# A change to a kernel

A Trainium2 kernel in Tile. Each change is traced through the code before it is run; then its result is given, and at the end why.

## The inputs

From the reference program:

~~~python
D_MODEL = 1024
BATCH = 1
SEQ = 256
DEPTH = 2
GRID_W = 64
CTX_LEN = 256
CHUNK = 128
EPS = 1e-6
ROPE_THETA = 10000.0
N_MOD = 9
A_WIDTH = D_MODEL // 2
A_GROUPS = 8
A_GROUP_DIM = A_WIDTH // A_GROUPS
ATT_HEADS = 8
ATT_KV_HEADS = 2
ATT_GROUP = ATT_HEADS // ATT_KV_HEADS
ATT_HEAD_DIM = (D_MODEL // 2) // ATT_HEADS
ATT_Q = ATT_HEADS * ATT_HEAD_DIM
ATT_KV = ATT_KV_HEADS * ATT_HEAD_DIM
EVEN_IN = 2 * A_WIDTH + ATT_Q + 2 * ATT_KV
EVEN_CAT = A_WIDTH + ATT_Q
ML_HEADS = 8
ML_QK_DIM = (D_MODEL // 2) // ML_HEADS
ML_V_DIM = D_MODEL // ML_HEADS
ML_QK = ML_HEADS * ML_QK_DIM
ML_V = ML_HEADS * ML_V_DIM
CONV_WIDTH = 3
ODD_IN = 2 * ML_QK + 2 * ML_V + 4 * ML_HEADS
FFN_HIDDEN = ((8 * D_MODEL // 3 + 127) // 128) * 128
N_EVEN = (DEPTH + 1) // 2
N_ODD = DEPTH // 2
kernel_name = "hybrid_gmlp_gqa_mlstm_dit_trunk"
_drawn_inputs = setup_inputs
def setup_inputs(seed: int = 0) -> dict:
    key = jax.random.key(seed)
    ks = jax.random.split(key, 24)
    def nrm(k, shape, scale=1.0):
        return jax.random.normal(k, shape, jnp.float32) * scale
    d, f = D_MODEL, FFN_HIDDEN
    gi = nrm(ks[18], (N_ODD, 2, ML_HEADS), 0.1)
    gf = jnp.linspace(3.0, 6.0, ML_HEADS, dtype=jnp.float32) + nrm(ks[19], (N_ODD, 2, ML_HEADS), 0.1)
    ml_gate_b = jnp.stack([gi[:, 0], gf[:, 0], gi[:, 1], gf[:, 1]], axis=1).reshape(N_ODD, 4 * ML_HEADS)
    return {
        "x": nrm(ks[0], (BATCH, SEQ, d)),
        "c": nrm(ks[1], (BATCH, d)),
        "ctx": nrm(ks[2], (BATCH, CTX_LEN, d)),
        "c_ctx": nrm(ks[3], (d,)),
        "mod_w": nrm(ks[4], (DEPTH, d, N_MOD * d), 0.5 * d ** -0.5),
        "mod_b": nrm(ks[5], (DEPTH, N_MOD * d), 0.1),
        "norm_g": 1.0 + nrm(ks[6], (DEPTH, 3, d), 0.1),
        "ffn_w13": nrm(ks[7], (DEPTH, 2, d, 2 * f), d ** -0.5),
        "ffn_w2": nrm(ks[8], (DEPTH, 2, f, d), f ** -0.5),
        "ab_w_in": nrm(ks[9], (N_EVEN, d, EVEN_IN), d ** -0.5),
        "ab_gate_norm_g": 1.0 + nrm(ks[10], (N_EVEN, A_WIDTH), 0.1),
        "ab_spatial_w": nrm(ks[11], (N_EVEN, A_GROUPS, CHUNK, CHUNK), CHUNK ** -0.5),
        "ab_spatial_b": 1.0 + nrm(ks[12], (N_EVEN, A_GROUPS, CHUNK), 0.1),
        "ab_q_norm_g": 1.0 + nrm(ks[13], (N_EVEN, ATT_HEAD_DIM), 0.1),
        "ab_k_norm_g": 1.0 + nrm(ks[14], (N_EVEN, ATT_HEAD_DIM), 0.1),
        "ab_w_out": nrm(ks[15], (N_EVEN, EVEN_CAT, d), EVEN_CAT ** -0.5),
        "ml_w_in": nrm(ks[16], (N_ODD, d, ODD_IN), d ** -0.5),
        "ml_conv_w": nrm(ks[17], (N_ODD, CONV_WIDTH, 2 * ML_QK), CONV_WIDTH ** -0.5),
        "ml_gate_b": ml_gate_b,
        "ml_out_norm_g": 1.0 + nrm(ks[20], (N_ODD, ML_V), 0.1),
        "ml_w_out": nrm(ks[21], (N_ODD, ML_V, d), ML_V ** -0.5),
        "final_norm_g": 1.0 + nrm(ks[22], (d,), 0.1),
    }
def setup_inputs(seed=0):
    import zlib
    import numpy as np
    out = dict(_drawn_inputs(seed))
    spreads = {}
    factors = {'ab_gate_norm_g': 3.298,
     'ab_spatial_b': 3.44,
     'ab_q_norm_g': 8.0,
     'ab_k_norm_g': 8.0,
     'ml_out_norm_g': 3.347}
    for name, (base, spread) in spreads.items():
        noise = np.random.default_rng([zlib.crc32(name.encode()), seed]).standard_normal(out[name].shape)
        drawn = base * np.exp(spread * noise) if base else spread * noise
        out[name] = jnp.asarray(drawn.astype(out[name].dtype))
    for name, factor in factors.items():
        out[name] = (out[name] * factor).astype(out[name].dtype)
    return out
~~~

## The kernel

This version passes the check below. Parts that the changes do not touch are left out, as marked.

~~~python
from contextlib import ExitStack
import concourse.bass as bass
import concourse.tile as tile
from concourse import mybir
from concourse.masks import make_identity
from concourse._compat import with_exitstack
F32 = mybir.dt.float32
F32R = mybir.dt.float32r
AF = mybir.ActivationFunctionType
ALU = mybir.AluOpType
AX = mybir.AxisListType
PSUM = bass.MemoryType.PSUM
P = 128
D = 1024
KD = D // P
T = 512
HT = 256
FH = 2816
KF = FH // P
# ... lines 20 to 32 stand in the diff
CHUNKS = ((0, 12), (12, 22))
MAXG = 12
POKES = (1, 3)
# ... lines 36 to 39 left out
def tile_trunk(
# ... lines 41 to 46 left out
    mod_w: bass.AP,
# ... lines 48 to 66 left out
):
# ... lines 68 to 72 left out
    const = ctx.enter_context(tc.tile_pool(name="const", bufs=1))
    zp = ctx.enter_context(tc.tile_pool(name="zp", bufs=1))
    rawp = ctx.enter_context(tc.tile_pool(name="rawp", bufs=4))
    whp = ctx.enter_context(tc.tile_pool(name="whp", bufs=NWH))
    tmp = ctx.enter_context(tc.tile_pool(name="tmp", bufs=2))
# ... lines 78 to 83 left out
    def wraw(src, k0, nk, c0, ncol, p=None):
        raw = (p or rawp).tile([P, 2048], F32, tag="raw", name="raw", bufs=7 if p else 4)
        v = raw[:, : nk * ncol].rearrange("p (k c) -> p k c", c=ncol)
        nc.sync.dma_start(
            out=v,
            in_=src[k0 * P : (k0 + nk) * P, c0 : c0 + ncol].rearrange("(k p) c -> p k c", p=P),
        )
        return v
# ... lines 92 to 99 left out
        pe.matmul(ps, ah, bh, start=start, stop=False)
        pe.matmul(ps, ah, bl, start=False, stop=False)
        pe.matmul(ps, al, bh, start=False, stop=stop)
# ... lines 103 to 118 left out
    xin = xstack.enter_context(tc.tile_pool(name="xin", bufs=4))
# ... lines 120 to 125 left out
    def load_mod(k):
        raw = xin.tile([P, KD, 2, P], F32, tag="raw", name="mod0", bufs=7)
        for v in range(2):
            nc.sync.dma_start(
                out=raw[:, :, v],
                in_=mod_w[0][:, v * D + k * P : v * D + (k + 1) * P].rearrange("(k p) c -> p k c", p=P),
            )
        return raw
# ... lines 134 to 143 left out
    brs = []
    for l in range(2):
        br = xin.tile([72, P], F32, tag="brows", name="brows", bufs=2)
# ... lines 147 to 154 stand in the diff
        act.activation(sq, xt, AF.Square, accum_out=stat[:, t : t + 1])
        for g in range(2):
            pt = bank("xT_ps")
# ... lines 158 to 164 left out
    def silu_c():
        ps = abank("c_ps")
        tr(ps[:, :16], crow, 16)
        act.activation(s_st[:, :, SOFF], ps[:, 0:8], AF.Silu)
        act.activation(s_st[:, :, SOFF + 1], ps[:, 8:16], AF.Silu)
    cols = const.tile([P, 84], F32, name="cols")
# ... lines 171 to 174 left out
    modb = const.tile([P, 2, 72], F32, name="modb")
    def columns():
        ps = abank("cols_ps")
# ... lines 178 to 182 left out
    modT = [const.tile([P, 72, 2], F32, name=f"modT{l}") for l in range(2)]
    def mod_round(k, raw):
        ps = abank("mod_ps")
        for i in range(4):
            for j in range(4):
# ... lines 188 to 194 stand in the diff
                    tile_position=(0, 32 * j),
                )
        return ps
    def mod_out(k, ps):
        sb = xin.tile([P, P], F32, tag="mod_sb", name="mod_sb", bufs=1)
        act.copy(sb, ps[:, :P])
        pt = abank("modT_ps")
        tr(pt[:, :P], sb)
        part = tmp.tile([P, 2, 2], F32, tag="mod_part", name="mod_part")
        pv = pt[:, :P].rearrange("p (k v c) -> p k v c", k=2, v=2)[:, :, :, 0:2]
# ... lines 205 to 249 stand in the diff
            tr(pt[:, v * P : (v + 1) * P], sb[:, v * P : (v + 1) * P])
        for v in range(nv):
            dve.tensor_tensor(
                modT[l][:, o, v].rearrange("p (i j) -> p i j", j=4),
                pt[:, v * P : (v + 1) * P].rearrange("p (j i) -> p i j", j=4)[:, :n],
# ... lines 255 to 287 stand in the diff
            modT[l][:, o].rearrange("p (m b) v -> p m b v", b=4),
            red.rearrange("p b (m v) -> p m b v", v=2),
# ... lines 290 to 320 stand in the diff
    def stats_from(acc, half):
        part, last = acc["sum"], acc["last"][half]
        st = abank("st_ps")
        for t in range(2):
            c0 = half * HT + t * P
            pe.matmul(st[:, t : t + 1], part[:, c0 : c0 + P], ones[:, 0:1], start=True, stop=False)
            pe.matmul(st[:, t : t + 1], last[:, t * P : (t + 1) * P], ones[:, 0:1], start=False, stop=True)
        return st[:, 0:2]
    pend = []
    def poke():
        if pend:
            pend.pop(0)()
    def settle():
        while pend:
            poke()
    def rstd(ssq):
        rs = tmp.tile([P, 2], F32, tag="rs", name="rs")
        rstd_of(rs, ssq, 1.0 / D)
        return rs
    def spread(rs):
        bc = abank("bc_ps")
        for t in range(2):
            dg = tmp.tile([P, P], F32, tag="diag", name="diag")
# ... lines 344 to 346 left out
    def norm_z(l, i, half, bc, A, ks, z):
        B = mvec(l, 3 * i)
        sl = slice(half * HT, (half + 1) * HT)
# ... lines 350 to 366 left out
    def norm_A(A, l, i, ks):
        n = ks.stop - ks.start
        nv = 1 if (l, 2 * (3 * i + 1)) >= LATROUND else 2
# ... lines 370 to 382 left out
        for half in range(2):
# ... lines 384 to 400 left out
            sq = tmp.tile([P, T], F32, tag="sil", name="sq", bufs=NSIL)
# ... lines 402 to 404 left out
            sq = tmp.tile([P, HT], F32, tag="sil", name="sqlast", bufs=NSIL)
            act.activation(sq[:, :n], hT[:, d, c0 : c0 + n], AF.Square)
            acc["last"][c0 // HT] = sq
    def new_acc():
        return {"sum": tmp.tile([P, T], F32, tag="acc", name="acc", bufs=1), "last": {}}
    class Next:
        def __init__(self, l, i, halves=2):
# ... lines 412 to 431 left out
        def half(self, acc, half):
# ... lines 433 to 445 left out
    class Final:
# ... lines 447 to 449 left out
        def feature(self, d):
            if self.hg is None:
# ... lines 452 to 454 left out
        def turn(self, hf):
# ... lines 456 to 460 left out
        def finish(self, acc):
            rs = rstd(stats_from(acc, 0))
            self.turn(1)
            for hf in range(2):
                for t in range(2):
                    o = self.ot[:, hf * 2 + t, :512]
                    if t == 0:
                        act.activation(o, self.ps[hf, t], AF.Copy, scale=rs[:, t : t + 1])
# ... lines 469 to 484 stand in the diff
                sil = tmp.tile([P, T], F32, tag="sil", name="sil", bufs=NSIL)
                act.activation(sil[:, :N], pg[:, :N], AF.Silu)
                dve.tensor_tensor(sil[:, :N], sil[:, :N], pu[:, :N], op=ALU.mult)
                act.copy(hh[:, f], sil[:, :N])
                dve.tensor_tensor(hl[:, f], sil[:, :N], hh[:, f].bitcast(F32), op=ALU.subtract)
            def hidden_raw(f, pg, pu):
                col = hp.tile([P, 2], F32, tag="col", name="col", bufs=2)
                gu = hp.tile([P, 2, HT], F32, tag="gu", name="gu", bufs=2)
                for n, ps in enumerate((pg, pu)):
                    dve.tensor_copy(col[:, n : n + 1], ps[:, HT : HT + 1])
                    dve.tensor_tensor(gu[:, n], ps[:, :HT], raw.bc, op=ALU.mult)
                sil = tmp.tile([P, T], F32, tag="sil", name="sil", bufs=NSIL)
                act.activation(sil[:, :HT], gu[:, 0], AF.Silu, bias=col[:, 0:1])
                dve.scalar_tensor_tensor(sil[:, :HT], gu[:, 1], col[:, 1:2], sil[:, :HT], op0=ALU.add, op1=ALU.mult)
                act.copy(hh[:, f], sil[:, :HT])
                dve.tensor_tensor(hl[:, f], sil[:, :HT], hh[:, f].bitcast(F32), op=ALU.subtract)
            for cc in range(KF // 2):
                if cc == 0 and first is not None:
                    for j in range(2):
                        hidden(j, first[0][2 * j], first[0][2 * j + 1])
                    continue
                if cc == 1 and first is not None:
# ... lines 507 to 511 left out
                if cc == 0:
# ... lines 513 to 528 left out
                    for n, (c0, c1) in enumerate(parts):
# ... lines 530 to 532 left out
                        if n == len(parts) - 1:
                            settle()
                        for a, k in order:
                            if a == 0 and k in POKES:
                                poke()
                            mm3(
                                pss[a][:, c0:c1], ws[a][0][:, k], ws[a][1][:, k],
                                z[0][:, k, c0:c1], z[1][:, k, c0:c1], k == 0, k == KD - 1,
# ... lines 541 to 543 left out
                else:
                    for j in range(2):
                        if cc == 1 and j == 0 and first is not None:
                            continue
                        pss = []
                        for r in (rg, ru):
                            wh, wl = wsplit(r[:, :, j * P : (j + 1) * P], KD, P)
                            ps = abank("ps") if raw is not None and cc == 1 else bank()
                            for k in range(KD):
# ... lines 553 to 559 stand in the diff
                last = dp == KD // 2 - 1
                for half, (c0, c1) in enumerate([(0, HT), (HT, T)] if last and N == T else [(0, N)]):
                    pss = [bank() for _ in range(2)]
                    for k0, nk in ((0, 8), (8, 7), (15, 7)):
                        if final is not None and last and k0 == 15:
                            final.turn(0)
                        r = wraw(w2[l, i], k0, nk, dp * 256, 256)
                        for j in range(2):
                            wh, wl = wsplit(r[:, :, j * P : (j + 1) * P], nk, P)
                            for k in range(nk):
                                kk = k0 + k
                                if half == 1 and j == 0 and kk in (2, 6):
                                    poke()
                                mm3(
# ... lines 574 to 584 stand in the diff
                            final.feature(dp * 2 + j)
                    if last and nxt is not None:
# ... lines 587 to 603 stand in the diff
            lat, ctx = slice(0, HT), slice(HT, T)
            lo4, hi4 = slice(0, 4), slice(4, 8)
            B = {"B11": (lo4, lat), "B21": (hi4, lat), "B22": (hi4, ctx), "T1": (lo4, ctx)}
            mov = {n: (z[0][:, ks, ts], z[1][:, ks, ts]) for n, (ks, ts) in B.items()}
            for n in ("T2", "T3", "T4"):
                mov[n] = tuple(hp.tile([P, 4, HT], F32R, name=f"{n}{p}") for p in "hl")
# ... lines 610 to 613 left out
            def z_sum(t, n, ts):
                for m, ks in enumerate((lo4, hi4)):
                    dve.tensor_tensor(t[:, 4 * m : 4 * m + 4], z[0][:, ks, ts].bitcast(F32), z[1][:, ks, ts].bitcast(F32), op=ALU.add)
            def z_tile(name):
                zf[name] = rawp.tile([P, KD, HT], F32, tag="raw", name=name, bufs=4)
                return zf[name]
            def combos():
# ... lines 621 to 624 left out
                dve.tensor_tensor(b22, b22, b11, op=ALU.add)
# ... lines 626 to 637 left out
            def src(cc, u, kh):
                c0 = (1 - u) * FH + cc * 256
                return W[kh * 512 : (kh + 1) * 512, c0 : c0 + 256].rearrange("(k p) c -> p k c", p=P)
            def half_tile(t, n):
                return t[:, n * 1024 : (n + 1) * 1024].rearrange("p (k c) -> p k c", c=256)
            class Pair:
                def __init__(self, cc):
                    self.cc = cc
                    self.w = {}
                    r = rawp.tile([P, 2048], F32, tag="raw", name="rsum", bufs=4)
                    self.raw = {"S3": half_tile(r, 0), "S1": half_tile(r, 1)}
# ... lines 649 to 655 stand in the diff
                def split(self, n):
                    raw = self.raw
                    if n == "S1":
                        dve.tensor_tensor(raw["S1"], raw["S1"], raw["g2"], op=ALU.add)
                    if n == "S2":
                        dve.tensor_tensor(raw["S3"], raw["a1"], raw["S1"], op=ALU.add)
                        dve.tensor_tensor(raw["a1"], raw["S3"], raw["g2"], op=ALU.add)
                    if n == "S4":
                        dve.tensor_tensor(raw["a1"], raw["a1"], raw["a2"], op=ALU.add)
                    self.w[n] = wsplit(raw["a1" if n in ("S2", "S4") else n], 4, 256)
            def product(ps, w, m, fresh):
                wh, wl = w
                mh, ml = mov[m]
                for j in range(2):
                    cs = slice(j * P, (j + 1) * P)
                    o = ps[:, j * HT : (j + 1) * HT]
                    for k in range(4):
                        for n, (a, b) in enumerate(((wh, mh), (wh, ml), (wl, mh))):
                            pe.matmul(
# ... lines 675 to 679 left out
                                skip_group_check=True,
                            )
            def store(f, n, h, ts):
                h3 = h.rearrange("p (j t) -> p j t", j=n)
# ... lines 684 to 698 stand in the diff
                def plain_up():
                    product(a, w["a2"], "B21", True)
# ... lines 701 to 703 left out
                    d = abank("pd")
                    product(d, w["S4"], "B22", True)
# ... lines 706 to 712 stand in the diff
                    nx.plain()
                if early:
                    pr.split("S3")
# ... lines 716 to 722 stand in the diff
                elif not early:
                    plain_up()
                dve.tensor_tensor(u3, u3, c, op=ALU.add)
                act.activation(u3, u3, AF.Silu, scale=-1.0)
                if not early:
                    pr.split("S4")
                product(b, w["g2"], "T4", False)
                sl = tmp.tile([P, T], F32, tag="sil", name="sl", bufs=NSIL)
                act.activation(sl, b, AF.Silu, scale=-1.0)
                if nx:
                    nx.split("a2")
                dve.tensor_tensor(s1, s1, a, op=ALU.add)
                if early:
                    dve.tensor_tensor(u2, u2, d, op=ALU.add)
                else:
                    product(c, w["S4"], "B22", False)
                dve.tensor_tensor(s1, s1, sl, op=ALU.mult)
                store(f, 2, s1, lat)
                if nx:
                    nx.split("S2")
                dve.tensor_tensor(u2, u2, c, op=ALU.add)
                dve.tensor_tensor(u2, u2, u3, op=ALU.mult)
                store(f, 2, u2, ctx)
            def hidden(f, pg, pu):
                sil = sil_tile("sil")
# ... lines 748 to 761 left out
            if first is not None:
# ... lines 763 to 765 left out
                cc = 2
                for n, ts in (("zlat", lat), ("zctx", ctx)):
                    z_sum(z_tile(n), n, ts)
                pr = Pair(cc)
# ... lines 770 to 775 left out
            else:
# ... lines 777 to 779 left out
                cc = 1
                z_sum(z_tile("zlat"), "zlat", lat)
                zctx[0] = z_tile("zctx")
                pr = Pair(cc)
                for n, ts in enumerate((lat, ctx)):
# ... lines 785 to 787 left out
                    if n == 1:
# ... lines 789 to 791 left out
                        pr.plain()
# ... lines 793 to 796 left out
                for n in ("a1", "a2", "S2", "S4"):
                    pr.split(n)
# ... lines 799 to 802 left out
            gate = tmp.tile([P, KD, 2], F32, tag="gate", name="gate")
            for ch, (f0, f1) in enumerate(CHUNKS):
                open_pair(pr)
                while cc * 2 < f1:
                    nx = Pair(cc + 1) if (cc + 1) * 2 < f1 else None
                    pair_products(pr, nx, cc * 2 - f0, ahead.pop())
                    ahead.append(False)
                    pr = nx
# ... lines 811 to 826 stand in the diff
                                "(k p) c -> p k c", p=P
                            ),
                        )
                        return wsplit(v, n, 256)
                    pss = [bank() for _ in range(2)]
                    kept = {}
                    for half, ts in enumerate((lat, ctx) if last else (slice(0, T),)):
                        for k0, n in blocks:
                            if k0 not in kept:
                                kept[k0] = load_block(k0, n)
                            wh, wl = kept[k0]
                            for j in range(2):
                                cs = slice(j * P, (j + 1) * P)
                                for k in range(n):
                                    kk = k0 + k
                                    if half == 1 and j == 0 and kk in (2, 6):
                                        poke()
                                    mm3(
# ... lines 845 to 860 stand in the diff
                        if ch == 0 and dp == 0:
                            late.append(finish)
                        else:
                            finish()
# ... lines 865 to 870 stand in the diff
    def fm_weights(src, c0):
        r = wraw(src, 0, KD, c0, 256)
        return [wsplit(r[:, :, j * P : (j + 1) * P], KD, P) for j in range(2)]
    def fm_body(ws, z, N, consume, between=None):
        for j in range(2):
            wh, wl = ws[j]
            ps = bank()
            for k in range(KD):
                mm3(ps[:, :N], wh[:, k], wl[:, k], z[0][:, k, :N], z[1][:, k, :N], k == 0, k == KD - 1)
                if k == 3 and N == T:
                    yield
                if k == 3 and between is not None:
                    between()
            consume(j, ps[:, :N])
            yield
    def tm_weights(src, c0):
        r = wraw(src, 0, KD, c0, 256)
        return [wsplit(r[:, 4 * s : 4 * s + 4, :], 4, 256) for s in range(2)]
    def tm_tile(ws, t, z, consume, between=None):
        ps = bank()
        o = ps[:, :256]
        sl = slice(t * P, (t + 1) * P)
# ... lines 893 to 907 left out
        for n, (_, body) in enumerate(chunks):
# ... lines 909 to 912 left out
    def out_proj(load, korder, zh, zl, N, gate, nxt):
        acc = new_acc()
# ... lines 915 to 947 left out
    def even_mixer(l, z, em, nxt):
# ... lines 949 to 1014 left out
        def k_transpose(t):
# ... lines 1016 to 1018 left out
            sl = slice(t * P, (t + 1) * P)
# ... lines 1020 to 1051 left out
        for n, _ in enumerate(tm_body(wkv, z, use_kv)):
# ... lines 1053 to 1066 left out
            wr = tmp.tile([P, T], F32, tag="sil", name="wr", bufs=NSIL).rearrange("p (g s) -> p g s", g=4)
# ... lines 1068 to 1075 left out
            w = tmp.tile([P, T], F32, tag="sil", name="gl", bufs=NSIL)[:, :n]
# ... lines 1077 to 1110 left out
            at = tmp.tile([P, T], F32, tag="sil", name="at", bufs=NSIL)
# ... lines 1112 to 1136 left out
        def att_score(n):
# ... lines 1138 to 1155 left out
            for w in range(2):
                dve.tensor_reduce(mx[:, w : w + 1], scs[w][:, :nk], axis=AX.X, op=ALU.max)
                rq = rsq[:, t, 4 * w + p : 4 * w + p + 1]
                dve.scalar_tensor_tensor(mx[:, w : w + 1], mx[:, w : w + 1], -1.0, rq, op0=ALU.mult, op1=ALU.mult)
                pr = em.tile([P, 512], F32, tag="pr", name="pr", bufs=4)
# ... lines 1161 to 1179 left out
        def att_value(n):
# ... lines 1181 to 1194 left out
            if p == 3:
                pv3 = pv.rearrange("p (i t) -> p i t", i=4)
                sl = slice(t * P, (t + 1) * P)
                act.copy(cath[:, 4:8, sl], pv3)
                dve.tensor_tensor(catl[:, 4:8, sl], pv3, cath[:, 4:8, sl].bitcast(F32), op=ALU.subtract)
        g = gmlp()
        next(g, None)
        k_transpose(2)
        next(g, None)
        k_transpose(3)
        att_score(0)
        next(g, None)
        att_score(1)
        def wout(dp):
            raw = rawp.tile([P, 2048], F32, tag="raw", name="raw")
            v = raw.rearrange("p (k c) -> p k c", c=256)
            cs = slice(dp * 256, (dp + 1) * 256)
            nc.sync.dma_start(out=v[:, 0:4], in_=ab_w_out[0, 0:512, cs].rearrange("(k p) c -> p k c", p=P))
            for w in range(2):
                nc.sync.dma_start(
                    out=v[64 * w : 64 * w + 64, 4:8],
# ... lines 1216 to 1227 stand in the diff
                if og_ is None:
                    og_ = out_proj(wout, [0, 1, 4, 5, 6, 7, 2, 3], cath, catl, T, mvec(l, 5), nxt)
                next(og_)
# ... lines 1231 to 1233 left out
        att_value(15)
        for _ in og_:
            pass
# ... lines 1237 to 1242 stand in the diff
            act.activation(y[:, :N], ps, AF.Copy, scale=convw[:, 1, j : j + 1])
            y3 = y[:, :N].rearrange("p (s t) -> p s t", t=HT)
            p3 = ps.rearrange("p (s t) -> p s t", t=HT)
            dve.scalar_tensor_tensor(
                y3[:, :, 1:HT], p3[:, :, 0 : HT - 1], convw[:, 0, j : j + 1], y3[:, :, 1:HT], op0=ALU.mult, op1=ALU.add
            )
            dve.scalar_tensor_tensor(
                y3[:, :, 0 : HT - 1], p3[:, :, 1:HT], convw[:, 2, j : j + 1], y3[:, :, 0 : HT - 1], op0=ALU.mult, op1=ALU.add
            )
            act.activation(dst, y[:, :N], AF.Silu)
        qT = om.tile([P, 4, HT], F32, name="qT")
        wq = [fm_weights(W, cq * 256) for cq in range(2)]
        for cq in range(2):
            for _ in fm_body(wq[cq], z, HT, lambda j, ps: conv_silu(cq * 2 + j, ps, HT, qT[:, cq * 2 + j]), poke):
# ... lines 1257 to 1259 left out
        gw = rawp.tile([P, 2048], F32, tag="raw", name="gw")
# ... lines 1261 to 1264 left out
        for gi, r0 in ((0, 0), (2, 32), (1, 64), (3, 96)):
# ... lines 1266 to 1280 left out
        for q in range(2):
            qr = slice(64 * q, 64 * q + 64)
            dve.tensor_copy(selh[qr], ident[qr, qr])
            for d in range(2):
                c0 = 64 * q + 32 * d
# ... lines 1286 to 1301 left out
        LI = om.tile([64, T], F32, tag="gt", name="LI", bufs=7)
# ... lines 1303 to 1319 left out
        cc = LI
        dve.tensor_tensor(cc, LI, bcum, op=ALU.subtract)
# ... lines 1322 to 1410 left out
        def states(p):
# ... lines 1412 to 1415 left out
            for n in range(3):
                for d in range(2):
                    t = seq[d][n]
                    c0 = 64 + 32 * d + 2 * p
# ... lines 1420 to 1461 left out
        def weights(h):
            p, w = h // 2, h % 2
            hp = slice(64 * w, 64 * w + 64)
# ... lines 1465 to 1490 left out
        def combine(h):
            p, w = h // 2, h % 2
            hp = slice(64 * w, 64 * w + 64)
            hs = om.tile([P, 2, ML_V], F32, tag="hs", name="hs", bufs=3)
            ss = om.tile([P, 2], F32, tag="ss", name="ss", bufs=3)
            for t in range(2):
# ... lines 1497 to 1512 left out
                dve.scalar_tensor_tensor(hs[:, t], nd3[:, 1, 0:ML_V], dn[:, 1:2], hs[:, t], op0=ALU.mult, op1=ALU.add)
# ... lines 1514 to 1528 left out
        ran = [0]
        def run(n):
            for _ in range(n):
# ... lines 1532 to 1538 stand in the diff
        run(4)
        states(0)
        weights(0)
        run(4)
        og_ = out_proj(lambda dp: wraw(ml_w_out[0], 0, KD, dp * 256, 256), list(range(KD)), rh, rl, HT, mvec(l, 5), nxt)
        for h in range(8):
# ... lines 1545 to 1553 left out
            for _ in range(OUT_STEPS.get(h, 0)):
                next(og_)
            if h > 0:
                readout(h - 1)
        for _ in range(OUT_STEPS[8]):
            next(og_)
        readout(7)
        for _ in og_:
# ... lines 1562 to 1578 left out
    wraws = [rawp.tile([P, 2048], F32, tag="raw", name="raw0", bufs=4).rearrange("p (k c) -> p k c", c=256) for _ in wcol]
    first = [bank() for _ in range(4)] + [abank() for _ in range(2)]
# ... lines 1581 to 1596 left out
    def mod_part(k):
# ... lines 1598 to 1605 left out
        for half in range(2):
            norm_z(0, 0, half, bcs[half], A, range(k, k + 1), z)
# ... lines 1608 to 1619 left out
            step(a, kk)
    for i in (2, 3):
        load_w(i, slice(0, KD), slice(P, 256))
# ... lines 1623 to 1644 stand in the diff
        odd_mixer(1, z, om, nxt)
    ffn(1, 1, nxt.z, HT, [(0, HT)], None, raw=nxt, final=Final())
ML_V = 128
def _rope_tables():
    import numpy as np
    axis = HD // 2
    inv = (10000.0 ** (-np.arange(0, axis, 2, dtype=np.float32) / np.float32(axis))).astype(np.float32)
# ... lines 1652 to 1655 left out
    tab[:, 0] = np.concatenate([np.cos(ar), np.cos(ar), np.cos(ac), np.cos(ac)], axis=1)
    tab[:, 1] = np.concatenate([-np.sin(ar), np.sin(ar), -np.sin(ac), np.sin(ac)], axis=1)
    return tab
_INS = [
    "x", "c", "ctx", "c_ctx", "mod_w", "mod_b", "norm_g", "ffn_w13", "ffn_w2",
# ... lines 1661 to 1684 left out
~~~

## The check

Each version is built for the chip and then run in the instruction-level simulator with its race detector on. The run must end, and the outputs must be finite and agree with the reference within bounds. A version can fail by a data race, a semaphore race, a deadlock, NaN or inf, wrong values, a read of memory that it has not written, or a refusal by the build. The simulator fills memory that was never written with NaN and refuses most reads of bytes that still belong to an earlier tile. Tile gives a tile its slot at its first write; tiles of one tag take their slots in the order in which the code first writes them, while other ready work may be reordered; a deadlock over slots is found when the kernel is built. The race detector takes semaphore waits and drains, with what follows from them, as order. Queue order serves between TensorE's matmuls and transposes, except in the row-tile case below; on another engine it does not order a compute instruction's write after an earlier compute instruction's read, whatever the distance. It also counts as data races, when nothing orders them, two engines on one PSUM bank and 32-partition quadrant, reads included; two matmuls from different row tiles of one tiling mode into one bank and quadrant; and two Pool instructions in which different Q7 cores both read or both write the same 16 partitions, the cores being counted from each operand's start partition. A wait on an engine's compute instruction covers its earlier compute instructions. Most reads of SBUF or PSUM bytes last written under another tensor's name are refused, padding included.

## Change 1, to the kernel above

~~~diff
--- before.py
+++ after.py
@@ -20,13 +20,18 @@
 EPS = 1e-6
 HD = 64
 LEAD = 60
-GROUPED = 400
-FILL = ((2.6, 2.2), (2.6, 2.2), (2.6, 2.2))
-GROUPS = (((6, 12), (16, 18)), ((0, 4), (6, 10), (10, 12), (12, 16), (16, 18)))
+GROUPS = (((6, 9),), ((0, 3), (6, 9), (12, 16), (16, 18)))
+DIRECT = (((0, (4, 5)), (0, (9,))), ((0, (16, 17)), (1, (3,))), ((1, (4, 5)), (1, (9,))))
+ONDVE = (((0, 6), (0, 7), (0, 8)), ((1, 0), (1, 1), (1, 2)), ((1, 6), (1, 7), (1, 8)))
+STEPS = (
+    ("D", "D", "D", "DV", "DVV", "VV", "VV", "V", "VVV", "VV", "VV", "VV", "V"),
+    ("V", "V", "V", "VV", "V", "VD", "V", "VD", "VD"),
+)
 LATROUND = (1, 10)
-MIXDIRECT = {4: (12, 13), 8: (14, 15)}
+MIXDIRECT = {1: (10, 11), 4: (12, 13), 7: (14, 15)}
+ODDDIRECT = (10, 14, 18)
 SOFF = 2
-FILLODD = range(13, 25)
+FILLODD = range(9, 33)
 NWH = 4
 NSIL = 3
 CHUNKS = ((0, 12), (12, 22))
@@ -147,8 +152,9 @@
         nc.sync.dma_start(out=br, in_=mod_b[l].rearrange("(r p) -> r p", p=P))
         brs.append(br)
     stat = const.tile([P, 4], F32, name="stat")
-    s_st = const.tile([P, KD, SOFF + 32], F32, name="s_st")
-    dve.memset(s_st, 0.0)
+    s_flat = const.tile([P, 4 * KD + 32], F32, name="s_st")
+    s_st = s_flat[:, : 4 * KD].rearrange("p (k c) -> p k c", c=4)
+    dve.memset(s_flat, 0.0)
     def token_tile(t):
         xt = xts[t]
         sq = xin.tile([P, D], F32, tag="raw", name="sq", bufs=7)
@@ -188,7 +194,7 @@
                 kh, v = j // 2, j % 2
                 pe.matmul(
                     ps[32 * j : 32 * (j + 1), :P],
-                    s_st[:, kh * 4 + i, SOFF:],
+                    s_flat[:, 4 * (kh * 4 + i) + SOFF : 4 * (kh * 4 + i) + SOFF + 32],
                     raw[:, kh * 4 + i, v, :],
                     start=(i == 0),
                     stop=(i == 3),
@@ -205,45 +211,54 @@
         bb = modb[:, 0, k : 2 * KD : KD].unsqueeze(2).to_broadcast([P, 2, 2])
         dve.tensor_tensor(part, pv[:, 0], bb, op=ALU.add)
         dve.tensor_tensor(modT[0][:, k : 2 * KD : KD, :], pv[:, 1], part, op=ALU.add)
-    filler = []
     group = {}
-    current = [None]
-    turn = [None]
     hidp = [None]
-    until = [(1, 17)]
-    def mod_round_dve(l, r, hp):
+    mraw, macc = [None], [None]
+    def mod_load(l, r, kh):
+        if mraw[0] is None:
+            return wraw(mod_w[l], 4 * kh, 4, r * 512, 512)
+        raw = mraw[0]().rearrange("p (k c) -> p k c", c=512)
+        nc.sync.dma_start(
+            out=raw,
+            in_=mod_w[l][512 * kh : 512 * (kh + 1), r * 512 : (r + 1) * 512].rearrange("(k p) c -> p k c", p=P),
+        )
+        return raw
+    def mod_round_dve(l, r):
         nv = 1 if (l, r) >= LATROUND else 2
-        acc = hp.tile([P, nv, 512], F32, tag="mod_acc", name="mod_acc", bufs=1)
+        r0, n = next((a, b - a) for a, b in GROUPS[l] if a <= r < b)
+        m = r - r0
+        acc = macc[0](m, nv)
         for kh in range(2):
-            raw = wraw(mod_w[l], 4 * kh, 4, r * 512, 512)
+            raw = mod_load(l, r, kh)
             for k in range(4):
                 for v in range(nv):
                     s1 = s_st[:, 4 * kh + k, SOFF + v : SOFF + v + 1]
                     if kh == 0 and k == 0:
-                        dve.tensor_scalar(acc[:, v], raw[:, k], s1, None, op0=ALU.mult)
+                        dve.tensor_scalar(acc[v], raw[:, k], s1, None, op0=ALU.mult)
                     else:
-                        dve.scalar_tensor_tensor(acc[:, v], raw[:, k], s1, acc[:, v], op0=ALU.mult, op1=ALU.add)
-                    if nv == 2 and v == 1 or nv == 1 and k % 2 == 1:
-                        yield
-        r0, n = next((a, b - a) for a, b in GROUPS[l] if a <= r < b)
-        m = r - r0
+                        dve.scalar_tensor_tensor(acc[v], raw[:, k], s1, acc[v], op0=ALU.mult, op1=ALU.add)
+                if nv == 2 or k % 2 == 1:
+                    yield
         if m == 0:
             group["ps"] = abank("mod_ps")
         ps = group["ps"]
-        with tc.high_priority(offset=GROUPED):
+        for v in range(nv):
             for j in range(4):
                 pe.matmul(
-                    ps[32 * j : 32 * (j + 1), : nv * P],
+                    ps[32 * j : 32 * (j + 1), v * P : (v + 1) * P],
                     onehot[:, MAXG - 1 - m : MAXG + 31 - m],
-                    acc[:, :, j * P : (j + 1) * P],
-                    start=(m == 0),
-                    stop=(m == n - 1),
+                    acc[v][:, j * P : (j + 1) * P],
+                    start=(m == 0 and v == 0),
+                    stop=(m == n - 1 and v == nv - 1),
                     tile_position=(0, 32 * j),
+                    skip_group_check=True,
                 )
         if m < n - 1:
+            yield
             return
         sb = tmp.tile([P, T], F32, tag="sil", name="mod_sb2", bufs=NSIL)
         act.copy(sb[:, : nv * P], ps[:, : nv * P])
+        yield
         pt = abank("modT_ps")
         o = slice(4 * r0, 4 * (r0 + n))
         for v in range(nv):
@@ -255,33 +270,34 @@
                 modb[:, l, o].rearrange("p (i j) -> p i j", j=4),
                 op=ALU.add,
             )
-    def mod_direct(l, rounds):
+        ready.update((l, i) for i in range(r0, r0 + n))
+    def mod_direct(l, rounds, halves=1):
         n = len(rounds)
         ps = abank("mdir_ps")
         for m, r in enumerate(rounds):
-            raws = [wraw(mod_w[l], 4 * kh, 4, r * 512, 512) for kh in range(2)]
-            for i in range(2):
+            for kh in range(2):
+                raw = mod_load(l, r, kh)
                 for j in range(4):
-                    k = 2 * j + i
+                    c0 = 4 * (4 * kh + j) + SOFF - 2 * m
                     pe.matmul(
                         ps[32 * j : 32 * (j + 1), :],
-                        s_st[:, k, SOFF - 2 * m : SOFF + 32 - 2 * m],
-                        raws[k // 4][:, k % 4],
-                        start=(m == 0 and i == 0),
-                        stop=(m == n - 1 and i == 1),
+                        s_flat[:, c0 : c0 + 32],
+                        raw[:, j],
+                        start=(m == 0 and kh == 0),
+                        stop=(m == n - 1 and kh == 1),
                         tile_position=(0, 32 * j),
                     )
-        return lambda: direct_columns(l, rounds, ps)
-    def direct_columns(l, rounds, ps):
-        n = len(rounds)
+                if (halves == 2 or kh == 1) and (m < n - 1 or kh == 0):
+                    yield
         sb = tmp.tile([P, T], F32, tag="sil", name="mdir_sb", bufs=NSIL)
         act.copy(sb, ps)
+        yield
         pt = abank("mdirT_ps")
         for b in range(4):
             tr(pt[:, b * P : (b + 1) * P], sb[:, b * P : (b + 1) * P])
-        red = tmp.tile([P, 4, 4], F32, tag="mod_red", name="mod_red", bufs=1)
+        red = tmp.tile([P, 4, 4], F32, tag="mod_red", name="mod_red", bufs=1)[:, :, : 2 * n]
         dve.tensor_reduce(
-            red, pt.rearrange("p (b j c) -> p b c j", b=4, j=4)[:, :, :4], axis=AX.X, op=ALU.add
+            red, pt.rearrange("p (b j c) -> p b c j", b=4, j=4)[:, :, : 2 * n], axis=AX.X, op=ALU.add
         )
         o = slice(4 * rounds[0], 4 * (rounds[0] + n))
         dve.tensor_tensor(
@@ -290,31 +306,12 @@
             modb[:, l, o].rearrange("p (m b) -> p m b", b=4).unsqueeze(3).to_broadcast([P, n, 4, 2]),
             op=ALU.add,
         )
-    def fill(n=1, more=True):
-        for _ in range(n):
-            while True:
-                if current[0] is None:
-                    if not filler or filler[0] > until[0]:
-                        return
-                    turn[0] = filler.pop(0)
-                    current[0] = mod_round_dve(*turn[0], hidp[0])
-                with tc.high_priority(offset=LEAD):
-                    done = next(current[0], "end") == "end"
-                if done:
-                    current[0] = None
-                    if n == 1 and not more:
-                        return
-                    continue
-                break
+        ready.update((l, r) for r in rounds)
+    ready = {(0, r) for r in range(4)}
+    def made(l, v):
+        return {(l, 2 * v), (l, 2 * v + 1)} <= ready
     def mvec(l, v):
-        end = next((b for a, b in GROUPS[l] if a <= 2 * v + 1 < b), 0) - 1
-        if end < 0:
-            return modT[l][:, v * 8 : (v + 1) * 8, :]
-        while current[0] is not None or filler:
-            nxt_round = turn[0] if current[0] is not None else filler[0]
-            if nxt_round > (l, end):
-                break
-            fill(1)
+        assert made(l, v), (l, v)
         return modT[l][:, v * 8 : (v + 1) * 8, :]
     def new_z(n=T):
         return tuple(zp.tile([P, KD, T + 2], F32R, tag=tag, name=tag)[:, :, :n] for tag in ("zhi", "zlo"))
@@ -469,16 +466,13 @@
                     else:
                         dve.tensor_scalar(o, self.ps[hf, t], rs[:, t : t + 1], None, op0=ALU.mult)
                     nc.sync.dma_start(out=out[0, t * P : (t + 1) * P, hf * 512 : (hf + 1) * 512], in_=o)
-    def ffn(l, i, z, N, parts, nxt, fill13=0, fill2=0, first=None, raw=None, final=None):
+    def ffn(l, i, z, N, parts, nxt, first=None, raw=None, final=None):
         acc = new_acc()
-        nf = [0.0]
-        def tick(n):
-            nf[0] += n
-            while nf[0] >= 1.0:
-                nf[0] -= 1.0
-                fill(1)
+        work = (s for r in (16, 17) for s in mod_round_dve(l, r))
         with tc.tile_pool(name=f"hid{l}{i}", bufs=1) as hp:
             hidp[0] = hp
+            mraw[0] = lambda: hp.tile([P, 2048], F32, tag="mraw", name="mraw", bufs=1)
+            macc[0] = lambda m, nv: [hp.tile([P, T], F32, tag="mod_acc", name="mod_acc", bufs=2)]
             hh = hp.tile([P, KF, N], F32R, name="hh")
             hl = hp.tile([P, KF, N], F32R, name="hl")
             def hidden(f, pg, pu):
@@ -553,7 +547,8 @@
                                 mm3(ps[:, :N], wh[:, k], wl[:, k], z[0][:, k, :N], z[1][:, k, :N], k == 0, k == KD - 1)
                             pss.append(ps)
                         hidden(cc * 2 + j, *pss)
-                        tick(fill13)
+                        if cc > 1:
+                            next(work, None)
             gate = tmp.tile([P, KD, 2], F32, tag="gate", name="gate")
             dve.tensor_scalar(gate[:, :, 0:1], mvec(l, 2 + 6 * i)[:, :, 0:1], 0.5, None, op0=ALU.mult)
             for dp in range(KD // 2):
@@ -574,11 +569,6 @@
                                     pss[j][:, c0:c1], wh[:, k], wl[:, k],
                                     hh[:, kk, c0:c1], hl[:, kk, c0:c1], kk == 0, kk == KF - 1,
                                 )
-                        if not last:
-                            tick(fill2)
-                        elif half == 0 and k0 == 0:
-                            while current[0] is not None or (until[0] == (0, 11) and filler and filler[0] <= until[0]):
-                                fill(1, more=False)
                     for j in range(2):
                         resid(acc, dp * 2 + j, pss[j][:, c0:c1], c0, c1 - c0, gate)
                         if final is not None:
@@ -587,17 +577,26 @@
                         nxt.half(acc, half)
             if final is not None:
                 final.finish(acc)
-    def ffn512(l, i, z, nxt, rates, first=None, direct=None):
+    def ffn512(l, i, z, nxt, direct, ondve, first=None):
         acc = new_acc()
-        nf = [0.0]
         W = w13[l, i]
-        def tick(n):
-            nf[0] += n
-            while nf[0] >= 1.0:
-                nf[0] -= 1.0
-                fill(1)
+        work = {
+            "D": (s for g in direct for s in mod_direct(*g, halves=2)),
+            "V": (s for g in ondve for s in rounds_of(*g)),
+        }
+        def rounds_of(l, r):
+            yield from mod_round_dve(l, r)
+        def advance(steps):
+            for s in steps:
+                next(work[s], None)
         with tc.tile_pool(name=f"hid{l}{i}", bufs=1) as hp:
             hidp[0] = hp
+            mraw[0] = lambda: hp.tile([P, 2048], F32, tag="q", name="mraw", bufs=2)
+            def acc_tiles(m, nv):
+                if m % 2:
+                    return [tmp.tile([P, T], F32, tag="sil", name="mod_acc", bufs=NSIL) for _ in range(nv)]
+                return [hp.tile([P, T], F32, tag="sl", name="mod_acc", bufs=2) for _ in range(nv)]
+            macc[0] = acc_tiles
             nh = max(b - a for a, b in CHUNKS)
             hh = hp.tile([P, nh, T], F32R, name="hh")
             hl = hp.tile([P, nh, T], F32R, name="hl")
@@ -649,7 +648,7 @@
                     nc.sync.dma_start(out=self.raw["S1"], in_=src(cc, 1, 0))
                 def plain(self):
                     r = rawp.tile([P, 2048], F32, tag="raw", name="rpl", bufs=4)
-                    t = hp.tile([P, 1024], F32, tag="a2", name="ra2", bufs=2)
+                    t = self.t = hp.tile([P, 2048], F32, tag="q", name="rq", bufs=2)
                     self.raw["a1"], self.raw["g2"], self.raw["a2"] = half_tile(r, 0), half_tile(r, 1), half_tile(t, 0)
                     for n, at in (("a1", (0, 0)), ("g2", (1, 1)), ("a2", (0, 1))):
                         nc.sync.dma_start(out=self.raw[n], in_=src(self.cc, *at))
@@ -684,15 +683,14 @@
                 act.copy(hh[:, f : f + n, ts], h3)
                 dve.tensor_tensor(hl[:, f : f + n, ts], h3, hh[:, f : f + n, ts].bitcast(F32), op=ALU.subtract)
             def sil_tile(name):
-                return hp.tile([P, T], F32, tag="sl", name=name, bufs=4)
-            def snap(ps, name):
-                s = sil_tile(name)
+                return hp.tile([P, T], F32, tag="sl", name=name, bufs=2)
+            def snap(ps, s):
                 act.copy(s, ps)
                 return s
             def open_pair(pr):
                 pr.b = bank("pb")
                 product(pr.b, pr.w["a1"], "B11", True)
-                pr.s1 = snap(pr.b, "s1")
+                pr.s1 = snap(pr.b, pr.t[:, 1024:1536])
             def pair_products(pr, nx, f, early):
                 b, w, s1 = pr.b, pr.w, pr.s1
                 a, c = bank("pa"), abank("pc")
@@ -706,7 +704,7 @@
                 else:
                     pr.split("S1")
                 product(b, w["S2"], "T2", False)
-                u2 = snap(b, "u2")
+                u2 = snap(b, pr.t[:, 1536:2048])
                 pr.split("S1" if early else "S3")
                 product(c, w["S1"], "T1", True)
                 if nx:
@@ -716,7 +714,7 @@
                 if nx:
                     nx.split("a1")
                 product(b, w["S3"], "T3", False)
-                u3 = snap(b, "u3")
+                u3 = snap(b, sil_tile("u3"))
                 pr.split("g2")
                 if nx:
                     open_pair(nx)
@@ -811,16 +809,17 @@
                     cc += 1
                 nk = f1 - f0
                 blocks = [(k, min(4, nk - k)) for k in range(0, nk, 4)]
-                late = []
+                late, spare = [], []
+                todo = iter(STEPS[ch])
                 for dp in range(KD // 2):
-                    if dp == 1 and ch == 0 and direct is not None:
-                        late.insert(0, mod_direct(l, direct))
                     if dp == 3 and ch == 0:
                         pr = Pair(cc)
                     last = ch == len(CHUNKS) - 1 and dp == KD // 2 - 1
                     def load_block(k0, n):
-                        r = rawp.tile([P, 2048], F32, tag="raw", name="raw2", bufs=4)[:, : n * 256]
-                        v = r.rearrange("p (k c) -> p k c", c=256)
+                        if not spare:
+                            t = rawp.tile([P, 2048], F32, tag="raw", name="raw2", bufs=4)
+                            spare.extend([half_tile(t, 1), half_tile(t, 0)])
+                        v = spare.pop()[:, :n]
                         nc.sync.dma_start(
                             out=v,
                             in_=w2[l, i][(f0 + k0) * P : (f0 + k0 + n) * P, dp * 256 : (dp + 1) * 256].rearrange(
@@ -845,16 +844,11 @@
                                         pss[j][:, ts], wh[:, k, cs], wl[:, k, cs],
                                         hh[:, kk, ts], hl[:, kk, ts], kk == 0, kk == nk - 1,
                                     )
-                            if ch == 0 and dp == 1 and k0 == 0:
-                                if len(late) > 1:
-                                    late.pop(0)()
+                            if half == 0:
+                                advance(next(todo, ""))
+                            if late and made(l, 2 + 6 * i):
                                 dve.tensor_scalar(gate, mvec(l, 2 + 6 * i), 0.5, None, op0=ALU.mult)
-                                late.pop(0)()
-                            if not last:
-                                tick(rates[ch] * n / 4)
-                            elif half == 0 and k0 == 0:
-                                while current[0] is not None or (until[0] == (0, 11) and filler and filler[0] <= until[0]):
-                                    fill(1, more=False)
+                                late.pop()()
                         def finish(dp=dp, pss=pss, ts=ts, ch=ch):
                             for j in range(2):
                                 resid(acc if ch else None, dp * 2 + j, pss[j][:, ts], ts.start, ts.stop - ts.start, gate)
@@ -865,6 +859,7 @@
                         if last:
                             nxt.half(acc, half)
                 if ch == 0:
+                    advance(next(todo, ""))
                     pr.plain()
                     for n in ("a1", "a2", "S2"):
                         pr.split(n)
@@ -1216,12 +1211,14 @@
                     in_=ab_w_out[0, 512 + 256 * w : 768 + 256 * w, cs].rearrange("(k p) c -> p k c", p=64),
                 )
             return v
-        og_ = None
+        mraw[0] = None
+        og_ = rounds = None
         for n in range(16):
             if n in MIXDIRECT:
-                columns_of = mod_direct(0, MIXDIRECT[n])
-            elif n - 1 in MIXDIRECT:
-                columns_of()
+                rounds = mod_direct(0, MIXDIRECT[n])
+            if rounds is not None:
+                with tc.high_priority(offset=LEAD):
+                    next(rounds, None)
             if n + 2 < 16:
                 att_score(n + 2)
             if next(g, "end") == "end":
@@ -1237,6 +1234,10 @@
     def odd_mixer(l, z, om, nxt):
         W = ml_w_in[0]
         hidp[0] = om
+        mraw[0] = None
+        macc[0] = lambda m, nv: [om.tile([P, 512], F32, tag="mod_acc", name="mod_acc", bufs=1)]
+        work = (s for r in range(12, 16) for s in mod_round_dve(l, r))
+        direct = mod_direct(l, (10, 11))
         VW = ML_V + 2
         def conv_silu(j, ps, N, dst):
             y = om.tile([P, T], F32, tag="gt", name="cy", bufs=7)
@@ -1532,7 +1533,10 @@
                 next(g, None)
                 ran[0] += 1
                 if ran[0] in FILLODD:
-                    fill(1)
+                    with tc.high_priority(offset=LEAD):
+                        next(work, None)
+                if ran[0] in ODDDIRECT:
+                    next(direct, None)
         run(8)
         run(4)
         columns()
@@ -1623,22 +1627,18 @@
     first = (first, wraws[2:])
     xstack.close()
     HALVES = [(0, HT), (HT, T)]
-    filler.extend([(0, r) for r in range(6, 12)] + [(0, 16), (0, 17)] + [(1, r) for r in range(18) if r not in (4, 5)])
     nxt = Next(0, 1)
-    until[0] = (0, 11)
-    ffn512(0, 0, z, nxt, FILL[0], first=first, direct=(4, 5))
+    ffn512(0, 0, z, nxt, DIRECT[0], ONDVE[0], first=first)
     z = nxt.z
     nxt = Next(0, 2)
     with tc.tile_pool(name="em", bufs=1) as em:
         even_mixer(0, z, em, nxt)
     z = nxt.z
     nxt = Next(1, 0)
-    until[0] = (1, 17)
-    ffn512(0, 1, z, nxt, FILL[1])
+    ffn512(0, 1, z, nxt, DIRECT[1], ONDVE[1])
     z = nxt.z
     nxt = Next(1, 1)
-    until[0] = (1, 17)
-    ffn512(1, 0, z, nxt, FILL[2], direct=(4, 5))
+    ffn512(1, 0, z, nxt, DIRECT[2], ONDVE[2])
     z = nxt.z
     nxt = Next(1, 2, 1)
     with tc.tile_pool(name="om", bufs=1) as om:
~~~

### Trace

1. The diff, in order.
 - Constants: GROUPS, DIRECT, ONDVE, STEPS, MIXDIRECT, ODDDIRECT and FILLODD replace GROUPED and FILL.
 - `s_st` becomes a view of `s_flat` [P, 64], four columns per k.
 - `mod_round`'s stationary window moves to `s_flat`.
 - `mod_round_dve` takes raw tiles from `mraw`, accumulators from `macc`, and issues one matmul per v.
 - `mod_direct` becomes a generator, and `ready`/`made`/an assert in `mvec` replace `fill`.
 - `ffn`: tags mraw (1) and mod_acc (2), with `work` stepped at cc > 1.
 - `ffn512`: work dict, tag q (2 × 8 KiB) replacing a2, sl 4→2, s1 and u2 moved into `pr.t`, half raw tiles through `spare`, a changed late gate.
 - Even and odd mixers: generator stepping. Tail: the calls.

2. Does `s_flat` give the right stationary columns? `4*KD+32` = 64 columns, all zeroed by `dve.memset(s_flat, 0.0)`; silu_c fills 4k+2 and 4k+3. `mod_round` at k=7 reads 30:62, in bounds. Its rows 0,1 are s(k). Rows 4,5 now hold s(k+1) products rather than zeros, but `[:, :, :, 0:2]` takes rows 0,1 only. In `mod_direct`, m=0 starts at 4k+2: rows 0,1 are s(k), and rows 2,3 are columns 4k+4 and 4k+5, zero. m=1 starts at 4k: rows 0,1 zero, rows 2,3 s(k). The reduction keeps `: 2 * n` rows, so the pollution from row 4 up is never read.

3. k coverage in `mod_direct`: k = 4kh+j, quadrant j accumulates kh=0,1, and the reduction over j sums four quadrants, so all eight k are included once. Start is at m=0, kh=0 for each quadrant. For n=1, `red` is [P,4,2] and its split into (m=1, v=2) matches the modT slice of four columns. Shapes agree.

4. `mod_round_dve` in PSUM: start is at m=0, v=0 only. Per the Trainium skill's PSUM page, that first matmul clears the bits of the bank in its quadrant, so v=1, writing disjoint columns without start, overwrites. At m=1 both column ranges accumulate. Another start for v=1 would clear v=0's bits; the code has none. `acc[v]` has nv entries: every round in ONDVE is below (1,10), so nv=2 with two tiles; rounds 12–17 of layer 1 have nv=1 and their lists hold one tile. Correct.

5. V counts in `ffn512`. A round yields 8 times over k plus once after its matmuls, so three rounds give 27 yields and the 28th next finishes. STEPS[0] holds 1+2+2+2+1+3+2+2+2+1 = 18 V; STEPS[1] holds 1+1+1+2+1+1+1+1+1 = 10. The total is 28, exactly enough. Entries: chunk 0 has nk=12, three blocks × four dp = 12, plus the extra `advance` = 13. Chunk 1 has 12 blocks and 9 entries, all used before dp 3.

6. D counts: a pair of rounds yields after m0kh0, m0kh1, m1kh0 and the copy. D5 finishes it and runs kh=0 of the single round; D6 does kh=1 and the copy; D7 finishes. STEPS gives 5+3 = 8, and the last returns None.

7. Does an `mvec` assert fire? The gate in (0,0) needs rounds 4,5, ready at D5, entry 4, which is dp 1's second block. `late` holds dp 0's finish by then, so the gate is written there and dp 1's finish follows. In (0,1) v=8 needs 16,17; in (1,0) v=2 needs 4,5: both lead their DIRECT list. The following norms need (0,6–9), (1,0–3) and (1,6–9), supplied by V28 and D7.

8. Even mixer: with halves=1 a pair takes three nexts, so 10,11 are ready at n=3, 12,13 at n=6 and 14,15 at n=9. `mvec(l, 5)` is called when `g` ends; gmlp's yield count is left out, so whether that precedes n=3 is not decided here. Odd mixer: direct finishes at ran=18; 8+4+4+4 = 20 runs precede `og_`. `work` needs 21 nexts from 9, ending at ran=29; the later run calls are left out, though FILLODD extends to 32. `ffn(1,1)`: 18 nexts at cc 2..10 against 11 needed.

9. Slots of tag q. `pr.t` is allocated in `plain`, before `open_pair` snaps s1 into columns 1024:1536; u2 takes 1536:2048, a2 0:1024, all disjoint. At most pr and nx live together: two slots. In chunk 0's dp loop no pair is plain, so mraw has both; a V raw is held across four steps while each D raw is consumed within its step. At the extra advance V18 ends round 7, so `pr.plain()` finds q free.

10. Tag sl: round 6 holds both slots from V1 to V9, round 8 from V19 to V27, all inside dp loops where no u3 is written. Round 7 takes two of three sil slots from V10 (entry 8) to V18 (entry 12); mdir_sb was written at D4 earlier, and chunk 1's sil users come after V18. One slot remains anyway. No cycle.

11. Can PSUM slots deadlock? Carried into chunk 1's products are mod_ps (V9 to V27) and mdir_ps from D5 to D6. `pc` makes three abanks. `first` holds four banks and two abanks while mod_ps is needed, which suggests at least three abanks; their number is on a left-out line. `pd` would need a fourth in an early pair; after the first pair `ahead.append(False)` applies on the printed lines. A residual risk, not shown to fail.

12. `spare`: the first pop is half 0, then half 1; n ≤ 4 fits 1024 columns, and each DMA writes exactly what `wsplit` reads. 12 blocks consume six whole tiles.

13. Space: in `ffn512`, a2 8192 + sl 8192 + mod_acc 4096 = 20480 bytes before; q 16384 + sl 4096 = 20480 after. `ffn` gains about 10 KiB, yet its hh and hl (45056 bytes) leave it well under `ffn512`'s 49152 plus 24576 for T2–T4. `s_flat` shrinks.

14. Late names: `rounds_of` is defined after the genexpr but looked up only on the first next. Printed `fill`, `filler`, `until` and `tick` uses are all removed.

15. Weighing: no fault is established. The riskiest new accesses are s1 and u2 inside `pr.t` and the raw tiles sharing tag q, closed by `plain` preceding `open_pair` and by V18 landing before `pr.plain()`. What remains open are the assert timing in the mixers and the abank count, both on lines left out. The exact step totals point to a version that should pass.

Verdict before the run: it passes the check (chance of passing: 82 in 100).

### Result

The version passed the check.

## Why change 1 passed

A near version deadlocked:

~~~text
DeadlockException: Deadlock detected!
Tile rq_2598 (needed by I-2601, InstDMACopy from kernel.py::653) is waiting for a slot of tag 'q' of pool 'hid00' (bufs=2); all of that tag's slots are held by rq_2241, rq_2372.
Tile u3_2404 (needed by I-2405, InstTensorCopy from kernel.py::687) is waiting for a slot of tag 'sl' of pool 'hid00' (bufs=2); all of that tag's slots are held by mod_acc_2228, mod_acc_2229.
Tile rsum_2963 (needed by I-2964, InstDMACopy from kernel.py::647) is waiting for a slot of tag 'raw' of pool 'rawp' (bufs=4); all of that tag's slots are held by rpl_2597, rpl_2823, rsum_2511, rsum_2737.
[cut]
~~~

From that version to this one:

~~~diff
--- before.py
+++ after.py
@@ -255,4 +255,5 @@
                 )
         if m < n - 1:
+            yield
             return
         sb = tmp.tile([P, T], F32, tag="sil", name="mod_sb2", bufs=NSIL)
~~~

It holds because `mod_round_dve` yields once more after each non-final round: `if m < n - 1:` followed by `yield`. A round then takes nine nexts, eight for k and one for its matmuls. `STEPS[0]` holds 18 V, so the closing `advance(next(todo, ""))` before `pr.plain()` ends round 7 exactly. Round 8 starts at V19, inside chunk 1's dp loop, and takes both "sl" slots (`bufs=2`) only after chunk 1's last u3 write.

Without that yield a round takes eight nexts: V17 finishes round 7 and starts round 8. Its two accumulators take both "sl" slots before chunk 1's products, and its remaining steps stand after them in the code. The message shows this: u3_2404 waits for "sl", held by mod_acc_2228 and mod_acc_2229. The wait of rq_2598 behind rq_2241 and rq_2372 likely follows, since u3 blocks the pairs that would free "q"; round 8's second raw load stands behind those same pairs in tag order.

The deciding rule, from the stated check, is that tiles of one tag are first written in code order; the slot counts come from the code.

On a chip. No chip run of this version is shown, and a pass in the simulator leaves that open.

The trace in hindsight. The forecast was right. Steps 5 and 10 decided it: nine yields a round, 18 V before chunk 1, and round 8 holding "sl" only from V19 to V27. Recounted, 18 and 10 V make 28 and the 28th next ends the third round. Step 8 left the mixers' assert timing open on left-out lines, and step 11 guessed the number of abanks from `first`; the pass settles both for the check. Steps 9 and 10 name the V18 boundary that the near version breaks, but do not say how little room it has: one yield fewer per round is enough.

To carry over. Where a generator's steps are placed by a table, count nexts per round including the yield after its last work, and check which slots the generator still holds when the code enters a section that first writes tiles of the same tag.
